# A change to a kernel

A Trainium2 kernel in raw Bass. Each change is traced through the code before it is run; then its result is given, and at the end why.

## The inputs

From the reference program:

~~~python
D_MODEL = 1024
BATCH = 1
SEQ = 128
DEPTH = 2
DEC_BATCH = 1
DEC_SEQ = 512
PAST_LEN = 256
GRID_W = 64
N_MIXERS = 2
N_GLA_LAYERS = (DEPTH + 1) // 2
N_DIFF_LAYERS = DEPTH // 2
GLA_HEADS = 4
GLA_DK = D_MODEL // 2 // GLA_HEADS
GLA_DV = D_MODEL // GLA_HEADS
GLA_HK = GLA_HEADS * GLA_DK
GLA_HV = GLA_HEADS * GLA_DV
GLA_RANK = 16
GLA_TAU = 16.0
GLA_CHUNK = 64
DIFF_HEADS = 8
DIFF_DH = D_MODEL // DIFF_HEADS // 2
DIFF_DV = 2 * DIFF_DH
ROPE_THETA = 10000.0
Q_BLOCK = 128
D_FF = (((8 * D_MODEL + 2) // 3 + 255) // 256) * 256
EPS = 1e-6
kernel_name = 'hybrid_gla_diffattn_diffusion_step'
_drawn_inputs = setup_inputs
def setup_inputs(seed: int = 0) -> dict:
    key = jax.random.key(seed)
    ks = iter(jax.random.split(key, 40))
    f32 = jnp.float32
    def nrm(shape, scale):
        return jax.random.normal(next(ks), shape, f32) * scale
    D = D_MODEL
    NG, ND = N_GLA_LAYERS, N_DIFF_LAYERS
    return {
        'x_prompt': nrm((BATCH, SEQ, D), 1.0),
        'x_sample': nrm((DEC_BATCH, DEC_SEQ, D), 1.0),
        'state_gla_fwd': nrm((DEC_BATCH, NG, GLA_HEADS, GLA_DK, GLA_DV), 1.0),
        'state_gla_bwd': nrm((DEC_BATCH, NG, GLA_HEADS, GLA_DK, GLA_DV), 1.0),
        'cache_diff_k': nrm((DEC_BATCH, ND, PAST_LEN, DIFF_HEADS, 2, DIFF_DH), 1.0),
        'cache_diff_v': nrm((DEC_BATCH, ND, PAST_LEN, DIFF_HEADS, DIFF_DV), 1.0),
        'c': nrm((DEC_BATCH, D), 1.0),
        'c_ctx': nrm((D,), 1.0),
        'w_ada': nrm((DEPTH, D, 6 * D), 0.5 * D ** -0.5),
        'b_ada': nrm((DEPTH, 6 * D), 0.01),
        'g_mix_norm': 1.0 + nrm((DEPTH, D), 0.02),
        'g_ffn_norm': 1.0 + nrm((DEPTH, D), 0.02),
        'w_gla_in': nrm((NG, D, 2 * GLA_HK + 2 * GLA_HV), D ** -0.5),
        'w_gla_g1': nrm((NG, 2, D, GLA_RANK), D ** -0.5),
        'w_gla_g2': nrm((NG, 2, GLA_RANK, GLA_HK), GLA_RANK ** -0.5),
        'b_gla_g': nrm((NG, 2, GLA_HK), 0.1),
        'g_gla_head': 1.0 + nrm((NG, GLA_DV), 0.02),
        'w_gla_out': nrm((NG, GLA_HV, D), GLA_HV ** -0.5),
        'w_diff_qkv': nrm((ND, D, 3 * D), D ** -0.5),
        'lam_q': nrm((ND, 2, DIFF_DH), 0.1),
        'lam_k': nrm((ND, 2, DIFF_DH), 0.1),
        'g_diff_head': 1.0 + nrm((ND, DIFF_DV), 0.02),
        'w_diff_out': nrm((ND, DIFF_HEADS * DIFF_DV, D), (DIFF_HEADS * DIFF_DV) ** -0.5),
        'w_ffn_gate': nrm((DEPTH, D, D_FF), D ** -0.5),
        'w_ffn_up': nrm((DEPTH, D, D_FF), D ** -0.5),
        'w_ffn_down': nrm((DEPTH, D_FF, D), D_FF ** -0.5),
        'g_final': 1.0 + nrm((D,), 0.02),
    }
def setup_inputs(seed=0):
    import zlib
    import numpy as np
    out = dict(_drawn_inputs(seed))
    spreads = {}
    factors = {'state_gla_fwd': 8.0,
     'state_gla_bwd': 8.0,
     'g_ffn_norm': 7.358,
     'g_gla_head': 8.0,
     'lam_k': 7.208,
     'g_diff_head': 64.0,
     'g_final': 7.78,
     'cache_diff_k': 3.278}
    for name, (base, spread) in spreads.items():
        noise = np.random.default_rng([zlib.crc32(name.encode()), seed]).standard_normal(out[name].shape)
        drawn = base * np.exp(spread * noise) if base else spread * noise
        out[name] = __import__('jax').numpy.asarray(drawn.astype(out[name].dtype))
    for name, factor in factors.items():
        out[name] = (out[name] * factor).astype(out[name].dtype)
    return out
~~~

## The kernel

This version passes the check below. Parts that the changes do not touch are left out, as marked.

~~~python
import math
from contextlib import ExitStack
import concourse.bass as bass
from concourse import mybir
F32 = mybir.dt.float32
F32R = mybir.dt.float32r
ALU = mybir.AluOpType
ACT = mybir.ActivationFunctionType
AX_X = mybir.AxisListType.X
P = 128
D = 1024
KD = D // P
# ... lines 13 to 18 left out
DEPTH = 2
GH, DK, DV = 4, 128, 256
RANK, TAU = 16, 16.0
CH = 64
NCH = T // CH
SCH = NS // CH
AH, DH = 8, 64
PAST = 256
KT = (PAST + T) // P
SK = PAST + NS
LAM_INIT = 0.8 - 0.6 * math.exp(-0.3)
FF = 2816
FT = FF // P
# ... lines 32 to 37 stand in the diff
FHALF = HT + 4
DIF_IN = FFN[0] + 2 * FHALF
DIF_OUT = DIF_IN + 3 * AH // 2
FFN[1] = DIF_OUT + 4
PAIRS = FFN[1] + 2 * FHALF
def head_unit(h, j):
    n = 3 * h + j
    return DIF_IN + n // 2, n % 2
def program(nc, x_prompt, x_sample, state_f, state_b, cache_k, cache_v, c, c_ctx, w_ada, b_ada, g_mix, g_ffn,
            w_in, w_g1, w_g2, b_g, g_head, w_out, w_qkv, lam_q, lam_k, g_dhead, w_dout, w_gate, w_up, w_down,
            g_final, consts, y_prompt, y_sample, new_f, new_b, new_k, new_v):
    ctx = ExitStack()
    with ctx:
# ... lines 51 to 53 left out
        def at(name, shape, dt, offset):
            n = 4
            for s in shape[1:]:
                n *= s
            assert offset + n <= nc.sbuf_usable_end, name
            return nc.alloc_sbuf_tensor_at(name, shape, dt, offset=offset), offset + n
        def keep(name, shape, dt=F32):
            t, cursor[0] = at(name, shape, dt, cursor[0])
            cursor[0] = (cursor[0] + 31) // 32 * 32
            return t
        def psum(name, shape):
            return ctx.enter_context(nc.psum_tensor(name, shape, F32))
        def sem(name):
            return ctx.enter_context(nc.semaphore(name))
        x = keep("x", [P, KD, T])
        h_at = cursor[0]
        h_hi = keep("h_hi", [P, KD, TW], F32R)
        h_lo = keep("h_lo", [P, KD, TW], F32R)
        raw_at, hi_at, lo_at = ([cursor[0] + (2 * i + s) * 4 * HT * P for s in range(2)] for i in range(3))
        w_raw = [keep(f"w_raw{s}", [P, HT * P]) for s in range(2)]
        w_hi = [keep(f"w_hi{s}", [P, HT * P], F32R) for s in range(2)]
        w_lo = [keep(f"w_lo{s}", [P, HT * P], F32R) for s in range(2)]
        ident = keep("ident", [P, P])
        ones = keep("ones", [P, P])
        mod_bias = keep("mod_bias", [P, 2 * 48])
# ... lines 79 to 86 stand in the diff
        a_raw = [keep(f"a_raw{s}", [P, 2, 512]) for s in range(4)]
        a_row = keep("a_row", [P, 512])
        area = cursor[0]
        def carve(start):
            here = [area + start]
            def take(name, shape, dt=F32):
# ... lines 93 to 98 stand in the diff
        o_buf = take("o_buf", [P, KD, T])
        take = carve(0)
        x_in = take("x_in", [P, NT, D])
        rows_a = take("rows_a", [2 * 48, P])
        rows_b = take("rows_b", [67, P])
        a_first_h, _ = at("a_first_h", [P, 5, 4 * 512], F32, h_at)
        take = carve(53 * KB)
        a_first_x = take("a_first_x", [P, KD - 5, 4 * 512])
        take = carve(20 * KB)
        sq_acc = take("sq_acc", [P, T])
        sq = [take(f"sq{s}", [P, T]) for s in range(2)]
        var = take("var", [P, T])
        rstd = take("rstd", [P, T])
# ... lines 112 to 115 left out
        take = carve(0)
# ... lines 117 to 120 left out
        take = carve(20 * KB)
        q_t = take("q_t", [P, T])
        k_t = take("k_t", [P, T])
        v_t = take("v_t", [P, T])
        v_tok = take("v_tok", [P, NT, DV])
        r_s = take("r_s", [P, 2, T])
        q_d = [take(f"q_d{d}", [P, T]) for d in range(2)]
        k_d = [take(f"k_d{d}", [P, T]) for d in range(2)]
        k_end = take("k_end", [P, NT, 2, DK])
        attn = take("attn", [P, T])
        state = take("state", [P, 2, 9, DV])
        state0 = take("state0", [P, 2, DV])
        za = [take(f"za{d}", [P, T]) for d in range(2)]
        zb = [take(f"zb{d}", [P, T]) for d in range(2)]
        o_tok = take("o_tok", [P, NT, DV])
        mask = take("mask", [P, 2, P])
# ... lines 137 to 147 stand in the diff
        o_f, o_sqr, o_var, o_inv = (take("o_f", [P, T]), take("o_sqr", [P, T]), take("o_var", [P, T]),
                                    take("o_inv", [P, T]))
        take = carve(43 * KB)
        q_hi = [take(f"q_hi{s}", [P, T], F32R) for s in range(2)]
        q_lo = [take(f"q_lo{s}", [P, T], F32R) for s in range(2)]
        kk_hi = [take(f"kk_hi{s}", [P, KT * P], F32R) for s in range(2)]
        kk_lo = [take(f"kk_lo{s}", [P, KT * P], F32R) for s in range(2)]
        vv = [take(f"vv{s}", [P, KT, P]) for s in range(2)]
        q_f, k_f, v_f = take("q_f", [P, T]), take("k_f", [P, T]), take("v_f", [P, T])
        wt = [take(f"wt{s}", [P, SK // P, 2 * P]) for s in range(2)]
        w_mapp, p1p = take("w_mapp", [P, P]), take("p1p", [P, P])
        stat = take("stat", [P, NT, 10])
        cos_t, sin_t = take("cos_t", [P, NS]), take("sin_t", [P, NS])
        rotated = [at(f"rotated{c}", [P, NS], F32, a_raw_at + 4 * NS * c)[0] for c in range(2)]
        roped = [at(f"roped{c}", [P, NS], F32, a_raw_at + 4 * NS * (2 + c))[0] for c in range(2)]
        def behind(unit_at, name, shape, dt=F32, skip=0):
            return at(name, shape, dt, unit_at + 4 * (KD + skip) * P)[0]
# ... lines 165 to 167 left out
        take = carve(0)
        y_tok = take("y_tok", [P, NT, D])
        take = carve(43 * KB)
# ... lines 171 to 175 left out
        misc = side[:, 1, :]
# ... lines 177 to 184 left out
        ada_mm, ada_row, ada_t, ada_mod = sem("ada_mm"), sem("ada_row"), sem("ada_t"), sem("ada_mod")
# ... lines 186 to 189 left out
        cond_zero, pick_ready = sem("cond_zero"), sem("pick_ready")
        rows_t, vecs_ready, cond_ready = sem("rows_t"), sem("vecs_ready"), sem("cond_ready")
# ... lines 192 to 226 left out
        def a_first(k):
            return a_first_h[:, k, :] if k < 5 else a_first_x[:, k - 5, :]
# ... lines 229 to 234 left out
        def step(h, name):
            if isinstance(h, int) and h == 0:
                return FIRST_STEPS.index(name)
            if isinstance(h, int) and h == GH:
# ... lines 239 to 256 left out
        buf2 = [work2, side[:, :, :], acc[1][:, :, :]]
        bufs = [b.rearrange("p b n -> p (b n)") for b in buf2]
        NB = len(bufs)
        turns_of = [(name, p + off) for p in range(-1, AH + 1) for name, off in RING if 0 <= p + off < AH]
        turn_no = {turn: i for i, turn in enumerate(turns_of)}
        buf_total = [len(range(b, len(turns_of), NB)) for b in range(NB)]
        def buf_of(h, name):
            return turn_no[name, h] % NB
        def count_of(h, name):
            return turn_no[name, h] // NB
        def live(h):
            return 0 <= h < AH
        ADA_TAIL = 16
        ADA_FFN = 17
# ... lines 271 to 276 stand in the diff
        @block.sync
        def _(sp):
            def load(pair, slot, src, kt=KD):
                if not (isinstance(pair, int) and pair == 0):
                    sp.wait_ge(lo_ready, unit(pair, slot) - 1)
                sp.dma_start(w_raw[slot][:, 0:kt * P].rearrange("p (k n) -> p k n", k=kt), src)\
                    .then_inc(raw_in[slot], 16)
            sp.dma_start(x_in[:, 0:NS // P, :], x_sample[0].rearrange("(t p) d -> p t d", p=P)).then_inc(x_land, 16)
            sp.dma_start(x_in[:, NS // P, :], x_prompt[0]).then_inc(x_land, 16)
            sp.dma_start(ident[:, :], consts[:, 0:P]).then_inc(const_in, 16)
            sp.dma_start(rows_b[51:59, :], c.rearrange("b (t p) -> (b t) p", p=P)).then_inc(row_in, 16)
            sp.dma_start(rows_b[59:67, :], c_ctx.rearrange("(t p) -> t p", p=P)).then_inc(row_in, 16)
            sp.dma_start(rows_b[0:16, :], g_mix.rearrange("l (t p) -> (l t) p", p=P)).then_inc(row_in, 16)
            sp.dma_start(rows_b[16:32, :], g_ffn.rearrange("l (t p) -> (l t) p", p=P)).then_inc(row_in, 16)
# ... lines 291 to 295 left out
            for k in range(KD):
                sp.dma_start(a_first(k), w_ada[0, k * P:(k + 1) * P, 0:4 * 512]).then_inc(a_first_in[k], 16)
# ... lines 298 to 308 left out
            def gla_head(h, first=False):
                if not first:
                    load(3 * h, 0, cols(w_in0, bass.ds(h * P, P)))
                    load(3 * h, 1, cols(w_in0, bass.ds(512 + h * P, P)))
                load(3 * h + 1, 0, cols(w_in0, bass.ds(1024 + h * DV, P)))
                load(3 * h + 1, 1, cols(w_in0, bass.ds(1024 + P + h * DV, P)))
                load(3 * h + 2, 0, cols(w_in0, bass.ds(2048 + h * DV, P)))
                load(3 * h + 2, 1, cols(w_in0, bass.ds(2048 + P + h * DV, P)))
# ... lines 317 to 319 left out
            def out_pairs(first, w):
                with sp.Fori(0, KD // 2) as i:
                    for s in range(2):
                        load(first + i, s, cols(w, bass.ds(i * 2 * P + s * P, P)))
            def ffn(layer):
                for half in range(2):
                    first = FFN[layer] + half * FHALF
                    with sp.Fori(0, HT) as i:
                        load(first + i, 0, cols(w_gate[layer], bass.ds(i * P + half * HT * P, P)))
                        load(first + i, 1, cols(w_up[layer], bass.ds(i * P + half * HT * P, P)))
                    down = w_down[layer, half * HT * P:(half + 1) * HT * P, :]
                    with sp.Fori(0, KD // 2) as i:
                        for s in range(2):
                            load(first + HT + i, s, cols(down, bass.ds(i * 2 * P + s * P, P), HT), HT)
# ... lines 334 to 355 left out
            with sp.Fori(1, KD // 2) as i:
                for s in range(2):
                    load(DIF_OUT + i, s, cols(w_dout0, bass.ds(i * 2 * P + s * P, P)))
# ... lines 359 to 369 left out
        def _(pool):
            def ada_block(b):
                layer = b // AB
                wl = w_ada[layer].rearrange("(k p) n -> p k n", p=P)
                for q in range(4):
                    if b > 4:
                        pool.wait_ge(ada_mm, 4 * b + q - 3)
                    pool.dma_start(a_raw[q][:, :, :], wl[:, 2 * q:2 * q + 2, bass.ds(b % AB * 512, 512)])\
# ... lines 378 to 381 left out
            for h in range(GH):
# ... lines 383 to 388 left out
                else:
                    pool.wait_ge(ada_mod, 4)
                pool.dma_start(state0[:, 0, :], state_f[0, 0, h]).then_inc(st_in, 16)
                pool.dma_start(state0[:, 1, :], state_b[0, 0, h]).then_inc(st_in, 16)
                if h >= 1:
                    for d, dst in ((0, new_f), (1, new_b)):
                        pool.wait_ge(st_upd, 2 * NDS * (h - 1) + NDS * (d + 1))
                        pool.dma_start(dst[0, 0, h - 1], state[:, d, 8, :]).then_inc(st_out[d], 16)
                for b in blocks[1:]:
                    ada_block(b)
            for d, dst in ((0, new_f), (1, new_b)):
                pool.wait_ge(st_upd, 2 * NDS * (GH - 1) + NDS * (d + 1))
                pool.dma_start(dst[0, 0, GH - 1], state[:, d, 8, :]).then_inc(st_out[d], 16)
            for b in range(ADA_TAIL, ADA_NORM2 + 1):
                ada_block(b)
            pool.wait_ge(unit_mm, unit(DIF_IN, 0))
            for dst, a in ((cos_t, 4 * P + T), (sin_t, 4 * P + T + NS)):
                pool.dma_start(dst[:, :], consts[:, a:a + dst.shape[1]]).then_inc(dif_in, 16)
# ... lines 407 to 437 left out
            ada_block(ADA_LAST)
# ... lines 439 to 443 left out
        def _(pe):
            def tile_products(slot, k, kt, hi, lo, out=None, more=0):
                out = acc[slot] if out is None else out
                for n, (w, a) in enumerate(((w_hi, hi), (w_hi, lo), (w_lo, hi))):
# ... lines 448 to 452 left out
            def gemm(pair, slot, kt, hi, lo, gaps={}, arrive=None, more=0, passed=False):
                pe.wait_ge(lo_ready, unit(pair, slot) + 1)
                if not (isinstance(pair, int) and pair == 0):
                    pe.wait_ge(acc_free[slot], pair)
                for k in range(kt):
                    if arrive:
                        arrive(k)
                    mm = tile_products(slot, k, kt, hi, lo, more=more)
# ... lines 461 to 467 left out
                pe.wait_ge(lo_ready, unit(pair, 1) + 1)
                for slot in range(2):
                    pe.wait_ge(acc_free[slot], pair)
                for k in range(KD):
                    arrive(k)
                    for slot in range(2):
                        mm = tile_products(slot, k, KD, h_hi_k, h_lo_k)
                        if k == KD - 1:
                            mm.then_inc(unit_mm, 1)
                    for f in gaps.get(k, ()):
                        f()
            def h_hi_k(k):
                return h_hi[:, k, :]
# ... lines 481 to 506 stand in the diff
                    mm = pe.matmul(out[:, 8 * j:8 * j + 8], a_row[:, j * P:(j + 1) * P], pick, start=True, stop=True)
                return mm
            pe.wait_ge(const_in, 16)
            pe.wait_ge(row_in, 16 * 9)
            pe.transpose(misc[:, 0:96], rows_a[:, :], ident[0:96, 0:96]).then_inc(rows_t, 1)
            pe.transpose(misc[:, 128:128 + 67], rows_b[:, :], ident[0:67, 0:67]).then_inc(rows_t, 1)
            def sum_squares(n):
                pe.wait_ge(sq_added, added_before(n + 1))
                parts = (sq_acc,) if n in LATE else (sq_acc, sq[(KD - 1) % 2])
                for part, squares in enumerate(parts):
                    if part:
                        pe.wait_ge(sq_ready, KD * (n + 1))
                    for s in range(2):
                        mm = pe.matmul(work2[:, s, 0:HALF], ones[:, :], squares[:, s * HALF:(s + 1) * HALF],
                                       start=(part == 0), stop=(part == len(parts) - 1))
                mm.then_inc(ss_mm, 1)
            def x_turn(k):
                if k >= 2:
                    pe.wait_ge(x_ready, 2 * (k - 1))
                for t in range(NT):
                    mm = pe.transpose(acc[k % 2][:, t // 4, (t % 4) * P:(t % 4 + 1) * P],
                                      x_in[:, t, k * P:(k + 1) * P], ident[:, :])
                mm.then_inc(x_tr, 1)
            def ada_first(k):
                if k == 0:
                    pe.wait_ge(cond_ready, 1)
# ... lines 533 to 539 stand in the diff
            pe.wait_ge(x_land, 32)
            for k in range(KD):
                x_turn(k)
                if 2 <= k < KD - 2:
                    ada_first(k - 2)
            pe.wait_ge(ones_set, 1)
            sum_squares(0)
            for k in range(KD - 4, KD):
                ada_first(k)
            pe.wait_ge(ada_row, 4)
            turn_first(acc[1][:, 0, :]).then_inc(ada_t, 4)
            def gates(h, d, name):
                if not (isinstance(h, int) and h == 0 and d == 0):
# ... lines 553 to 559 left out
            def five(h, name, pieces):
                pe.wait_ge(work_free, step(h, name))
                for t in range(NT):
                    mm = pe.transpose(work_t[:, t * P:(t + 1) * P], pieces(t), ident[:, :])
# ... lines 564 to 589 left out
            def outputs(h, part):
# ... lines 591 to 594 left out
                for t in (range(4) if part == 0 else (4,)):
                    r = t % 4
                    inter = [(d, cc) for d in range(2) for cc in range(2) if state_in(d, 2 * t + cc) is not None]
                    pe.matmul(work[:, r, :], attn[:, t * P:(t + 1) * P], v_tok[:, t, :], start=True, stop=False,
                              skip_group_check=True)
                    for i, (d, cc) in enumerate(inter):
                        mm = pe.matmul(work[cc * CH:(cc + 1) * CH, r, :],
                                       q_d[d][:, t * P + cc * CH:t * P + (cc + 1) * CH],
                                       state_in(d, 2 * t + cc), start=False, stop=(i == len(inter) - 1),
                                       skip_group_check=True)
# ... lines 605 to 621 left out
            def gla_head(h):
                first = isinstance(h, int) and h == 0
# ... lines 624 to 668 left out
            ada_block(ADA_TAIL)
# ... lines 670 to 672 left out
            ada_turn(ADA_TAIL)
# ... lines 674 to 687 left out
            def ffn(layer, n, beside=None, blocks=({}, {})):
                for half in range(2):
# ... lines 690 to 693 left out
                    if half == 0:
                        pe.wait_ge(sh_lo, LATE[n] + 1)
                        up(0, ({6: [lambda: sum_squares(n)]},
                               {2: [lambda: ada_block(beside)], 6: [lambda: ada_turn(beside)]} if beside else {}),
# ... lines 698 to 720 left out
            ada_whole(ADA_NORM2)
            def begin(h, name):
# ... lines 723 to 725 left out
                elif b == 1:
                    pe.wait_ge(ada_mod, ADA_NORM2 + 1)
# ... lines 728 to 762 left out
            def turn(h, name, tiles):
                out = begin(h, name)
                for t, tile in enumerate(tiles):
                    mm = pe.transpose(out[:, t * P:(t + 1) * P], tile, ident[:, :])
# ... lines 767 to 873 left out
            ada_block(ADA_LAST)
            out_steps(0, KD - 1, KD)
            ada_turn(ADA_LAST)
# ... lines 877 to 880 left out
            for k in range(KD):
# ... lines 882 to 884 left out
                for t in range(NT):
                    mm = pe.transpose(acc[k % 2][:, t // 4, (t % 4) * P:(t % 4 + 1) * P], y_t[k % 2][:, t * P:(t + 1) * P],
                                      ident[:, :])
                mm.then_inc(y_mm, 1)
        @block.scalar
        def _(act):
            def split_hi(pair, slot, kt=KD):
                act.wait_ge(raw_in[slot], 16 * (pair + 1))
                if not (isinstance(pair, int) and pair == 0):
                    act.wait_ge(unit_mm, unit(pair, slot) - 1)
                act.activation(w_hi[slot][:, 0:kt * P], w_raw[slot][:, 0:kt * P], ACT.Copy).then_inc(hi_ready, 1)
# ... lines 896 to 911 left out
                act.activation(y, y, ACT.Exp, scale=-0.5).then_inc(y0_ready, 1)
            def modulate(n):
                l, part = n // 2, n % 2
                act.wait_ge(gain_ready, 2 * (n + 1))
                for k in range(KD):
                    sh = l * 48 + (3 * part) * 8 + k
                    act.wait_ge(xn_ready, KD * WHOLE[n] + k + 1)
                    if k >= 2:
                        act.wait_ge(h_ready, KD * n + k - 1)
                    act.activation(h_f[k % 2][:, 0:NS], x_n[k % 2][:, 0:NS], ACT.Identity,
                                   bias=mods[:, sh, 0:1], scale=gain[:, n, 0, k:k + 1]).then_inc(hf_ready, 1)
                    act.activation(h_f[k % 2][:, NS:T], x_n[k % 2][:, NS:T], ACT.Identity,
                                   bias=mods[:, sh, 1:2], scale=gain[:, n, 1, k:k + 1]).then_inc(hf_ready, 1)
# ... lines 925 to 936 stand in the diff
                act.activation(x[:, k, NS:T], acc[k % 2][:, 1, 0:NP], ACT.Copy).then_inc(x_ready, 1)
                squares(0, k, lambda: act.wait_ge(x_ready, 2 * k + 2))
            norm_inv_sqrt(0, 0)
            split_hi(0, 0)
            act.wait_ge(g1_in, 16 * 2)
            act.activation(g1_hi[:, :, :], g1_raw[:, :, :], ACT.Copy).then_inc(g1h, 1)
            modulate(0)
            act.wait_ge(zero_set, 2)
            act.wait_ge(g1_mm, 1)
            act.activation(z1[0:2 * RANK, :].rearrange("p (s n) -> p s n", s=2), acc[1][0:2 * RANK, :, 0:HALF],
                           ACT.Copy).then_inc(z1_ready, 1)
            def gate_logs(h, d, name):
                i = 2 * h + d
                act.wait_ge(work_mm, step(h, name) + 1)
                if not (isinstance(h, int) and h == 0):
                    act.wait_ge(work_mm, step(h - 1, ("Tf", "Tb")[d]) + 1)
                act.activation(za[d][:, :].rearrange("p (s n) -> p s n", s=2), work2[:, :, 0:HALF], ACT.Identity,
                               bias=vecs[:, bias_col(h, d)]).then_inc(work_free, 1)
# ... lines 955 to 959 left out
                act.activation(zb[d][:, :], zb[d][:, :], ACT.Ln, bias=1.0).then_inc(z_step, 1)
# ... lines 961 to 967 left out
            def read_acc(pair, slot, dst, func, src=None):
                src = acc[slot] if src is None else src
                act.wait_ge(unit_mm, unit(pair, slot) + 1)
                return act.activation(dst.rearrange("p (s n) -> p s n", s=2), src[:, :, 0:HALF], func)\
                    .then_inc(acc_free[slot], 1)
            def k_end_read(h, d, name):
                act.wait_ge(work_mm, step(h, name) + 1)
                if isinstance(h, int) and h == 0 and d == 0:
                    act.wait_ge(zero_set, 3)
                for cc in range(2):
                    rows = slice(cc * CH, (cc + 1) * CH)
                    op = act.activation(k_end[rows, :, cc, :], work_t[rows, :].rearrange("p (t n) -> p t n", t=NT),
                                        ACT.Copy)
                op.then_inc(work_free, 1)
            def o_squares(h, part):
                act.wait_ge(work_free, step(h, "Oa" if part == 0 else "Ob") + 1)
                for t in (range(4) if part == 0 else (4,)):
                    if NT * (h - 1) + t:
                        act.wait_ge(o_sq, NT * (h - 1) + t)
                    act.activation(sq_dump[:, :], o_tok[:, t, :], ACT.Square, accum_out=small[:, t:t + 1])\
# ... lines 988 to 993 left out
            def gla_head(h):
                first = isinstance(h, int) and h == 0
# ... lines 996 to 1004 left out
                read_acc(p, 0, q_t[:, :], ACT.Copy)
# ... lines 1006 to 1012 left out
                read_acc(p, 1, k_t[:, :], ACT.Copy)
# ... lines 1014 to 1017 left out
                read_acc(p + 1, 0, v_t[:, :], ACT.Copy)
# ... lines 1019 to 1022 left out
                read_acc(p + 1, 1, v_t[:, :], ACT.Copy)
# ... lines 1024 to 1028 left out
                read_acc(p + 2, 0, r_s[:, 0, :], ACT.Silu)
                read_acc(p + 2, 1, r_s[:, 1, :], ACT.Silu)
# ... lines 1031 to 1033 left out
            def first_o_hi(k, name):
                act.wait_ge(work_free, step(k // 2 + 1, name) + 1)
                act.activation(h_hi[:, k, 0:T], o_buf[:, k, :], ACT.Copy).then_inc(oh_ready, 1)
# ... lines 1037 to 1043 left out
            ada_rows(ADA_TAIL)
            first_o_hi(KD - 2, "OT0")
            first_o_hi(KD - 1, "OT1")
            def scaled_hi(n, k, first):
# ... lines 1048 to 1053 left out
                act.activation(h_hi[:, k, 0:NS], x[:, k, 0:NS], ACT.Copy, scale=gain[:, n, 0, k:k + 1])
                act.activation(h_hi[:, k, NS:T], x[:, k, NS:T], ACT.Copy, scale=gain[:, n, 1, k:k + 1]).then_inc(hh_ready, 1)
            def projection(first, n, begun=False):
# ... lines 1057 to 1068 left out
                act.activation(h_hi[:, :, T:T + 2], mods[:, sh:sh + KD, :], ACT.Copy).then_inc(sh_hi, 1)
# ... lines 1070 to 1076 left out
            def ffn(layer, n, m, last_split, beside=None, blocks=({}, {})):
                for half in range(2):
                    first = FFN[layer] + half * FHALF
                    done = HT * (2 * layer + half)
                    def up(i, last, before=None, after=None):
# ... lines 1082 to 1087 left out
                        for a, b, v in ((0, NS, 0), (NS, T, 1)):
                            op = act.activation(silu_g[:, a:b], gate_n[:, a:b], ACT.Silu, bias=shift_w[:, 0, v:v + 1])
                        op.then_inc(silu_ready, 1)
                        act.wait_ge(hidf_ready, done + i + 1)
                        act.activation(hid_hi[:, bass.ds(i, 1), :].rearrange("p a n -> p (a n)"), hid_f[:, :],
                                       ACT.Copy).then_inc(hidh_ready, 1)
# ... lines 1094 to 1097 left out
                    if half == 0:
# ... lines 1099 to 1101 left out
                        def power():
                            act.wait_ge(ln_ready, m + 1)
                            act.activation(rstd[:, :], rstd[:, :], ACT.Exp, scale=-0.5).then_inc(y0_ready, 1)
                            if beside:
                                ada_rows(beside)
# ... lines 1107 to 1134 left out
            ada_rows(ADA_NORM2)
# ... lines 1136 to 1146 left out
            def unit_read(h, j):
# ... lines 1148 to 1159 left out
                dst, src = (q_f, k_f, v_f)[j], acc[1 if h == 0 and j == 1 else 0]
                act.activation(dst[:, :].rearrange("p (s n) -> p s n", s=2), src[:, :, 0:HALF], ACT.Copy,
                               scale=-DH ** -0.5 if j == 0 else 1.0).then_inc(acc_free[slot], 1)
            def v_copy(h):
# ... lines 1164 to 1169 left out
                free(act.activation(vv[h % 2][:, 2:, :].rearrange("p t n -> p (t n)"), out[:, 0:T], ACT.Copy), h, "VT")
            def past_hi(h):
# ... lines 1172 to 1174 left out
                act.activation(kk_hi[h % 2][:, 0:PAST], out[:, 0:PAST], ACT.Copy).then_inc(kc_hi, 1)
            def q_hi_part(h):
# ... lines 1177 to 1179 left out
                act.activation(q_hi[h % 2][:, :], q_f[:, :], ACT.Copy).then_inc(qs_hi, 1)
            def k_hi_part(h):
# ... lines 1182 to 1184 left out
                act.activation(kk_hi[h % 2][:, PAST:], k_f[:, :], ACT.Copy).then_inc(ks_hi, 1)
            def exps(h, q, m):
# ... lines 1187 to 1195 left out
                free(act.activation((w_map, p1)[m][q % 2][:, :], bufs[buf_of(h, name)][:, 0:SK], ACT.Exp,
                                    bias=stat[:, q, m:m + 1], scale=-1.0, accum_out=stat[:, q, 4 + m:5 + m]), h, name)
            def prompt_exps(h):
# ... lines 1199 to 1204 left out
                for m in range(2):
                    op = act.activation((w_mapp, p1p)[m][:, :], buf2[buf_of(h, "SP")][:, m, 0:P], ACT.Exp,
                                        bias=stat[:, 4, m:m + 1], scale=-1.0, accum_out=stat[:, 4, 4 + m:5 + m])
                free(op, h, "SP")
            def scaled(h, q):
# ... lines 1210 to 1213 left out
                act.activation(w[:, :], w[:, :], ACT.Copy, scale=stat[:, q, 6:7]).then_inc(t_ready[q], 1)
            def w_read(h, q):
# ... lines 1216 to 1218 left out
                op = act.activation(wt[q // 2][:, :, (q % 2) * P:(q % 2 + 1) * P],
                                    out[:, 0:SK].rearrange("p (t n) -> p t n", n=P), ACT.Copy)
                if q:
                    free(op, h, f"T{q}")
            def prompt_w_read(h):
                if not live(h):
                    return
                free(act.activation(wtp[:, :], done(h, "T0")[:, SK:SK + P], ACT.Copy), h, "T0")
            def o_read(h, pp):
# ... lines 1228 to 1232 left out
                op = act.activation(o_f[:, 2 * pp * P:2 * (pp + 1) * P], out[:, 0:2 * P], ACT.Copy)
                if pp:
                    op = act.activation(o_f[:, NS:T], out[:, 512:512 + P], ACT.Copy)
# ... lines 1236 to 1252 left out
            def o_hi(k):
                act.wait_ge(ob_ready, k + 1)
                act.wait_ge(unit_mm, unit(DIF_OUT, 0))
                act.activation(h_hi[:, k, 0:T], o_buf[:, k, :], ACT.Copy).then_inc(oh_ready, 1)
# ... lines 1257 to 1304 left out
            ada_rows(ADA_LAST)
# ... lines 1306 to 1308 left out
            for k in range(KD):
                act.wait_ge(y_mm, k + 1)
                act.activation(y_tok[:, 0:NS // P, k * P:(k + 1) * P],
                               acc[k % 2][:, 0, :].rearrange("p (t n) -> p t n", n=P), ACT.Copy).then_inc(y_copied, 1)
                act.activation(y_tok[:, NS // P, k * P:(k + 1) * P], acc[k % 2][:, 1, 0:P], ACT.Copy)\
                    .then_inc(y_copied, 1)
        @block.vector
        def _(dve):
# ... lines 1317 to 1320 left out
            def add_squares(n, k):
# ... lines 1322 to 1326 left out
                dve.tensor_tensor(sq_acc[:, :], sq_acc[:, :], sq[k % 2][:, :], ALU.add).then_inc(sq_added, 1)
            def variance(n, v):
                dve.wait_ge(ss_mm, n + 1)
                dve.tensor_scalar(v.rearrange("p (s n) -> p s n", s=2), work2[:, :, 0:HALF], 1.0 / D, EPS,
                                  ALU.mult, ALU.add).then_inc(var_ready, 1)
            def newton_step(m, v, y, t):
# ... lines 1333 to 1338 left out
                dve.scalar_tensor_tensor(out=y, in0=t, scalar=1.5, in1=y, op0=ALU.add, op1=ALU.mult)\
                    .then_inc(newton, 1)
            def mods_ready(blocks):
                dve.wait_ge(ada_mod, blocks)
            def gains(n):
# ... lines 1344 to 1347 left out
                for v in range(2):
                    dve.scalar_tensor_tensor(out=gain[:, n, v, :], in0=mods[:, sc:sc + KD, v], scalar=1.0,
                                             in1=vecs[:, g0:g0 + KD], op0=ALU.add, op1=ALU.mult)\
                        .then_inc(gain_ready, 1)
            def x_norm(n, m, k):
                dve.wait_ge(newton, 3 * m + 3)
                if k >= 2:
                    dve.wait_ge(hf_ready, 2 * (KD * WHOLE[n] + k - 1))
                dve.tensor_tensor(x_n[k % 2][:, :], x[:, k, :], rstd[:, :], ALU.mult).then_inc(xn_ready, 1)
            def modulate(n, m, begun=0):
                for k in range(KD + 1):
                    if begun <= k < KD:
                        x_norm(n, m, k)
                    if k >= 1:
                        dve.wait_ge(hh_ready, KD * n + k)
# ... lines 1363 to 1373 stand in the diff
            dve.tensor_copy(mod_bias[:, :], misc[:, 0:96]).then_inc(vecs_ready, 1)
            dve.tensor_copy(vecs[:, :], misc[:, 128:128 + 67]).then_inc(vecs_ready, 1)
            for k in range(1, KD):
# ... lines 1377 to 1383 stand in the diff
            dve.wait_ge(g1h, 1)
            dve.tensor_tensor(g1_lo[:, :, :], g1_raw[:, :, :], g1_hi[:, :, :].bitcast(F32), ALU.subtract)\
                .then_inc(g1l, 1)
            dve.wait_ge(ada_mm, 16)
            dve.tensor_copy(a_row[:, :], misc).then_inc(ada_row, 4)
            for k in range(2):
                x_norm(0, 0, k)
            dve.wait_ge(ada_t, 4)
            for b in range(4):
                dve.tensor_tensor(mods[:, 4 * b:4 * b + 4, :],
                                  acc[1][:, 0, 0:32].rearrange("p (j b v) -> p b j v", b=4, v=2)[:, b],
                                  mod_bias[:, 4 * b:4 * b + 4].unsqueeze(2).to_broadcast([P, 4, 2]), ALU.add).then_inc(ada_mod, 1)
            gains(0)
            modulate(0, 0, 2)
            def log_decay(h, d):
# ... lines 1399 to 1405 left out
                src, dst = (za[d][:, :], zb[d][:, :]) if d == 0 else (za[d][:, ::-1], zb[d][:, ::-1])
                dve.tensor_tensor_scan(dst, chunk_mask[:, :], src, 0.0, ALU.mult, ALU.add).then_inc(scanned, 1)
            def decayed(h, d):
# ... lines 1409 to 1412 left out
                if not (isinstance(h, int) and h == 0):
# ... lines 1414 to 1421 left out
                dve.tensor_tensor(za[d][:, :].rearrange("p (n c) -> p n c", c=CH),
                                  k_d[d][:, :].rearrange("p (n c) -> p n c", c=CH),
                                  decay[:, d, :].unsqueeze(2).to_broadcast([P, NCH, CH]), ALU.mult)\
                    .then_inc(ke_ready, 1)
            def masked(h, d, name):
                dve.wait_ge(work_mm, step(h, name) + 1)
                dst = attn if d == 0 else zb[1]
                dve.tensor_tensor(dst[:, :].rearrange("p (t n) -> p t n", t=NT),
                                  work_t.rearrange("p (t n) -> p t n", t=NT),
                                  mask[:, d, :].unsqueeze(1).to_broadcast([P, NT, P]), ALU.mult)\
# ... lines 1432 to 1435 left out
                dve.tensor_tensor(attn[:, :], attn[:, :], zb[1][:, :], ALU.add).then_inc(attn_ready, 1)
# ... lines 1437 to 1440 left out
            def states(h, d, between={}):
# ... lines 1442 to 1444 left out
                for i, n in enumerate((DS_F, DS_B)[d]):
# ... lines 1446 to 1450 left out
                    else:
                        if number:
                            dve.wait_ge(st_upd, number)
                        dve.scalar_tensor_tensor(out=state_out(d, n), in0=before, scalar=decay[:, d, n:n + 1],
                                                 in1=spare[:, i % 2, :], op0=ALU.mult, op1=ALU.add)\
# ... lines 1456 to 1463 left out
            def o_norm(h):
# ... lines 1465 to 1467 left out
                dve.tensor_scalar(v, small[:, 0:NT], 1.0 / DV, EPS, ALU.mult, ALU.add).then_inc(on_step, 1)
# ... lines 1469 to 1474 left out
                dve.scalar_tensor_tensor(out=y, in0=t, scalar=1.5, in1=y, op0=ALU.add, op1=ALU.mult)\
# ... lines 1476 to 1480 left out
            def o_gate(h, j, name):
# ... lines 1482 to 1485 left out
                dve.scalar_tensor_tensor(out=o_buf[:, 2 * g + j, :], in0=work_t, scalar=vecs[:, G_GH + j:G_GH + j + 1],
                                         in1=r_s[:, j, :], op0=ALU.mult, op1=ALU.mult).then_inc(work_free, 1)
            def gla_head(h):
# ... lines 1489 to 1503 left out
                ada_mods(blocks[0])
# ... lines 1505 to 1512 left out
                ada_mods(blocks[1])
# ... lines 1514 to 1519 left out
                ada_mods(blocks[2])
# ... lines 1521 to 1538 left out
            def add_to_x(pair, slot, k, part):
                dve.wait_ge(unit_mm, unit(pair, slot) + 1)
                g = part * 8 + k
                one = bass.ds(g, 1) if not isinstance(g, int) else slice(g, g + 1)
                xk = x[:, k, :] if isinstance(k, int) else x[:, bass.ds(k, 1), :].rearrange("p a n -> p (a n)")
                for half, lo, hi, v in ((0, 0, HALF, 0), (1, HALF, NS, 0), (1, NS, T, 1)):
                    op = dve.scalar_tensor_tensor(out=xk[:, lo:hi],
                                                  in0=acc[slot][:, half, lo - half * HALF:hi - half * HALF],
                                                  scalar=mods[:, one, v], in1=xk[:, lo:hi],
                                                  op0=ALU.mult, op1=ALU.add)
                op.then_inc(acc_free[slot], 1)
            def scaled_lo(n, k):
                dve.wait_ge(hh_ready, KD * n + k + 1)
                for a, b, v in ((0, NS, 0), (NS, T, 1)):
                    op = dve.scalar_tensor_tensor(out=h_lo[:, k, a:b], in0=x[:, k, a:b], scalar=gain[:, n, v, k:k + 1],
                                                  in1=h_hi[:, k, a:b].bitcast(F32), op0=ALU.mult, op1=ALU.subtract)
                op.then_inc(h_ready, 1)
            def projection(first, l, n, beside=None, begun=False):
                gains(n)
                last = KD // 2 - 1
                def add(k):
                    add_to_x(first + k // 2, k % 2, k, l * 6 + 2)
                for i in range(last):
                    if not (begun and i == 0):
                        split_lo(first + i, 1)
                    split_lo(first + i + 1, 0)
                    if i == 0:
                        mods_ready(AB * l + 6)
                    for s in range(2):
                        add(2 * i + s)
                        add_squares(n, 2 * i + s)
                    if beside and i == 0:
                        ada_mods(beside)
                split_lo(first + last, 1)
                dve.wait_ge(sh_hi, LATE[n] + 1)
                sh = l * 48 + 24
                dve.tensor_tensor(h_lo[:, :, T:T + 2], mods[:, sh:sh + KD, :], h_hi[:, :, T:T + 2].bitcast(F32), ALU.subtract)\
                    .then_inc(sh_lo, 1)
                add(KD - 2)
                split_lo(first + last + 1, 0)
                for k in range(KD - 1):
                    scaled_lo(n, k)
                add_squares(n, KD - 2)
                add(KD - 1)
                split_lo(first + last + 1, 1)
                scaled_lo(n, KD - 1)
                add_squares(n, KD - 1)
            def ffn(layer, n, m, last_split, beside=None, blocks=({}, {})):
                for half in range(2):
                    first = FFN[layer] + half * FHALF
                    done = HT * (2 * layer + half)
                    def unscaled(i, slot, dst):
                        dve.wait_ge(unit_mm, unit(first + i, slot) + 1)
                        dve.tensor_copy(shift_w[:, slot, :], acc[slot][:, 1, HALF:HALF + 2])
                        dve.tensor_tensor(dst[:, :].rearrange("p (s n) -> p s n", s=2), acc[slot][:, :, 0:HALF],
                                          rstd[:, :].rearrange("p (s n) -> p s n", s=2), ALU.mult).then_inc(acc_free[slot], 1)
                    def first_up():
# ... lines 1596 to 1600 left out
                        if beside:
                            ada_mods(beside)
                        unscaled(0, 1, up_n)
                        finish(0)
                    def finish(i):
                        dve.wait_ge(acc_free[1], first + i + 1)
                        dve.wait_ge(silu_ready, done + i + 1)
                        for a, b, v in ((0, NS, 0), (NS, T, 1)):
                            op = dve.scalar_tensor_tensor(out=hid_f[:, a:b], in0=up_n[:, a:b], scalar=shift_w[:, 1, v:v + 1],
                                                          in1=silu_g[:, a:b], op0=ALU.add, op1=ALU.mult)
# ... lines 1611 to 1613 left out
                        dst = hid_lo[:, bass.ds(i, 1), :].rearrange("p a n -> p (a n)")
                        up_part = hid_hi[:, bass.ds(i, 1), :].rearrange("p a n -> p (a n)").bitcast(F32)
                        dve.tensor_tensor(dst, hid_f[:, :], up_part, ALU.subtract).then_inc(hidl_ready, 1)
                    def up(i, last, b=None):
# ... lines 1618 to 1620 left out
                        if b:
                            ada_mods(b)
# ... lines 1623 to 1649 left out
            projection(GLA_OUT, 0, 1, ADA_TAIL, begun=True)
# ... lines 1651 to 1653 left out
            ada_mods(ADA_NORM2)
# ... lines 1655 to 1662 left out
            dve.tensor_reduce(small[:, 32:34], lam_in[:, 0, :].rearrange("p (m d) -> p m d", m=2), AX_X, ALU.add)\
                .then_inc(lam_step, 1)
            dve.tensor_scalar(small[:, 36:37], vecs[:, G_DH:G_DH + 1], 1.0 - LAM_INIT, None, ALU.mult)\
# ... lines 1666 to 1692 left out
            def rope_add(h, c):
# ... lines 1694 to 1696 left out
                dve.tensor_tensor((q_f, k_f)[c][:, 0:NS], roped[c][:, :], rotated[c][:, :], ALU.add)\
# ... lines 1698 to 1724 left out
            def maxima(h, q, m):
                if not live(h):
                    return
                dve.tensor_reduce(stat[:, q, m:m + 1], done(h, f"S{q}{m}")[:, 0:SK], AX_X, ALU.min)\
                    .then_inc(mx_done[q][m], 1)
            def prompt_maxima(h):
# ... lines 1731 to 1733 left out
                dve.tensor_reduce(stat[:, 4, 0:2], buf2[buf_of(h, "SP")][:, :, 0:P], AX_X, ALU.min).then_inc(mxp_done, 1)
# ... lines 1735 to 1742 left out
            def combine(h, q):
# ... lines 1744 to 1748 left out
                dve.scalar_tensor_tensor(out=w[:, :], in0=p[:, :], scalar=stat[:, q, 8:9], in1=w[:, :],
                                         op0=ALU.mult, op1=ALU.add).then_inc(w_ready[q], 1)
            def o_variance(h):
# ... lines 1752 to 1754 left out
                free(dve.tensor_scalar(o_var[:, :].rearrange("p (s n) -> p s n", s=2), buf2[buf_of(h, "SS")][:, :, 0:HALF],
                                       1.0 / (2 * DH), EPS, ALU.mult, ALU.add), h, "SS")
# ... lines 1757 to 1819 left out
            ada_mods(ADA_LAST)
# ... lines 1821 to 1825 left out
            for k in range(KD):
                if k >= 2:
                    dve.wait_ge(y_mm, k - 1)
                dve.scalar_tensor_tensor(out=y_t[k % 2][:, :], in0=x[:, k, :], scalar=vecs[:, G_FIN + k:G_FIN + k + 1],
# ... lines 1830 to 1833 left out
_OUTS = [(1, NP, D), (1, NS, D), (1, 1, GH, DK, DV), (1, 1, GH, DK, DV), (1, 1, NP, AH, 2, DH), (1, 1, NP, AH, 2 * DH)]
# ... lines 1835 to 1867 left out
~~~

## The check

Each version is built for the chip and then run in the instruction-level simulator with its race detector on. The run must end, and the outputs must be finite and agree with the reference within bounds. A version can fail by a data race, a semaphore race, a deadlock, NaN or inf, wrong values, a read of memory that it has not written, or a refusal by the build. The simulator fills memory that was never written with NaN and refuses most reads of bytes that still belong to an earlier tile.

## Change 1, to the kernel above

~~~diff
--- before.py
+++ after.py
@@ -32,6 +32,7 @@
 HT = FT // 2
 AB = 12
 CG = 32
+CW = 24
 GLA_IN = 0
 GLA_OUT = GLA_IN + 3 * GH
 FFN = [GLA_OUT + 4, 0]
@@ -79,8 +80,8 @@
         vecs = keep("vecs", [P, 67])
         mods = keep("mods", [P, 2 * 48, 2])
         gain = keep("gain", [P, 4, 2, KD])
-        cond = keep("cond", [P, KD, CG])
-        row_pick = keep("row_pick", [P, 2])
+        cond = keep("cond", [P, KD, CG + CW])
+        row_pick = keep("row_pick", [P, CG])
         lam_neg = keep("lam_neg", [P, 1])
         small = keep("small", [P, 64])
         a_raw_at = cursor[0]
@@ -93,6 +94,7 @@
                 t, here[0] = at(name, shape, dt, here[0])
                 here[0] = (here[0] + 31) // 32 * 32
                 return t
+            take.here = here
             return take
         G_MIX, G_FFN, G_FIN, B_G, G_GH, G_DH, C_S, C_P = 0, 16, 32, 40, 48, 50, 51, 59
         take = carve(0)
@@ -137,11 +139,12 @@
         chunk_mask = take("chunk_mask", [P, T])
         z1 = take("z1", [P, T])
         g2 = take("g2", [P, 2, 512])
+        g1_at = take.here[0]
         g1_raw = take("g1_raw", [P, KD, 2 * RANK])
         g1_hi = take("g1_hi", [P, KD, 2 * RANK], F32R)
         g1_lo = take("g1_lo", [P, KD, 2 * RANK], F32R)
         decay = take("decay", [P, 2, NCH])
-        sq_dump = take("sq_dump", [P, DV])
+        sq_dump, _ = at("sq_dump", [P, DV], F32, g1_at)
         take = carve(20 * KB)
         w_map = [take(f"w_map{s}", [P, SK]) for s in range(2)]
         p1 = [take(f"p1{s}", [P, SK]) for s in range(2)]
@@ -271,6 +274,13 @@
         ADA_UP = [{3: 18, 6: 19}, {0: 20, 4: 21}]
         ADA_NORM2 = 22
         ADA_LAST = 23
+        ADA_GROUPS = [(4, ADA_TAIL), (ADA_TAIL + 1, ADA_NORM2), (ADA_LAST, ADA_LAST)]
+        def ada_group(b):
+            return next((lo, hi) for lo, hi in ADA_GROUPS if lo <= b <= hi)
+        def ada_ends(b):
+            return ada_group(b)[1] == b
+        def cond_at(k, place):
+            return cond[:, k, CW - 2 * place:CW - 2 * place + CG]
         def ada_blocks_of(h):
             return [4 + 3 * h + j for j in range(3)]
         block = ctx.enter_context(nc.Block())
@@ -481,26 +491,29 @@
             def h_lo_k(k):
                 return h_lo[:, k, :]
             def ada_sums(b, out):
+                lo, hi = ada_group(b)
                 for q in range(4):
                     pe.wait_ge(a_in[q], 16 * (b - 3))
                 for j in range(2):
                     for q in range(4):
-                        mm = pe.matmul(out[q * CG:(q + 1) * CG, 0:512], cond[:, 2 * q + j, :], a_raw[q][:, j, :],
-                                       start=(j == 0), stop=(j == 1))
+                        mm = pe.matmul(out[q * CG:(q + 1) * CG, 0:512], cond_at(2 * q + j, b - lo), a_raw[q][:, j, :],
+                                       start=(b == lo and j == 0), stop=(b == hi and j == 1), skip_group_check=True)
                 return mm
             def ada_block(b):
-                pe.wait_ge(ada_mod, b)
+                if ada_group(b)[0] == b:
+                    pe.wait_ge(ada_mod, b)
                 ada_sums(b, misc).then_inc(ada_mm, 4)
             def ada_turn(b):
+                if not ada_ends(b):
+                    return
                 pe.wait_ge(ada_row, b + 1)
-                if b == 4:
-                    pe.wait_ge(pick_ready, 1)
-                turn_sums(misc).then_inc(ada_t, 1)
-            def turn_sums(out):
+                pe.wait_ge(pick_ready, 1)
+                lo, hi = ada_group(b)
+                n = 2 * (hi + 1 - lo)
                 for j in range(4):
-                    mm = pe.matmul(out[:, 2 * j:2 * j + 2], a_row[:, j * P:(j + 1) * P], row_pick[:, :],
+                    mm = pe.matmul(misc[:, n * j:n * (j + 1)], a_row[:, j * P:(j + 1) * P], row_pick[:, 0:n],
                                    start=True, stop=True)
-                return mm
+                mm.then_inc(ada_t, n // 2)
             def turn_first(out):
                 pick = ident[:, :].rearrange("p (b r) -> p b r", r=CG)[:, :, 0:2]
                 for j in range(4):
@@ -533,7 +546,7 @@
                     pe.wait_ge(vecs_ready, 2)
                 pe.wait_ge(a_first_in[k], 16)
                 for b in range(4):
-                    mm = pe.matmul(misc[b * CG:(b + 1) * CG, :], cond[:, k, :], a_first(k)[:, b * 512:(b + 1) * 512],
+                    mm = pe.matmul(misc[b * CG:(b + 1) * CG, :], cond_at(k, 0), a_first(k)[:, b * 512:(b + 1) * 512],
                                    start=(k == 0), stop=(k == KD - 1))
                 if k == KD - 1:
                     mm.then_inc(ada_mm, 16)
@@ -925,12 +938,14 @@
                     act.wait_ge(hf_ready, 2 * (KD * WHOLE[n] + k + 1))
                     act.activation(h_hi[:, k, 0:T], h_f[k % 2][:, :], ACT.Copy).then_inc(hh_ready, 1)
             def ada_rows(b):
+                if not ada_ends(b):
+                    return
                 act.wait_ge(ada_mm, 4 * b + 4)
-                act.activation(a_row[:, :], misc, ACT.Copy).then_inc(ada_row, 1)
+                act.activation(a_row[:, :], misc, ACT.Copy).then_inc(ada_row, b + 1 - ada_group(b)[0])
             act.wait_ge(vecs_ready, 2)
             act.wait_ge(cond_zero, 1)
-            act.activation(cond[:, :, 0], vecs[:, C_S:C_S + KD], ACT.Silu)
-            act.activation(cond[:, :, 1], vecs[:, C_P:C_P + KD], ACT.Silu).then_inc(cond_ready, 1)
+            act.activation(cond[:, :, CW], vecs[:, C_S:C_S + KD], ACT.Silu)
+            act.activation(cond[:, :, CW + 1], vecs[:, C_P:C_P + KD], ACT.Silu).then_inc(cond_ready, 1)
             for k in range(KD):
                 act.wait_ge(x_tr, k + 1)
                 act.activation(x[:, k, 0:NS], acc[k % 2][:, 0, :], ACT.Copy).then_inc(x_ready, 1)
@@ -1363,11 +1378,15 @@
                         dve.tensor_tensor(h_lo[:, k - 1, 0:T], h_f[(k - 1) % 2][:, :], h_hi[:, k - 1, 0:T].bitcast(F32),
                                           ALU.subtract).then_inc(h_ready, 1)
             def ada_mods(b):
-                dve.wait_ge(ada_t, b + 1)
-                dst = mods[:, 4 * b:4 * b + 4, :] if isinstance(b, int) else mods[:, bass.ds(4 * b, 4), :]
-                bias = mod_bias[:, 4 * b:4 * b + 4] if isinstance(b, int) else mod_bias[:, bass.ds(4 * b, 4)]
-                dve.tensor_tensor(dst, misc[:, 0:8].rearrange("p (j v) -> p j v", v=2),
-                                  bias.unsqueeze(2).to_broadcast([P, 4, 2]), ALU.add).then_inc(ada_mod, 1)
+                if not ada_ends(b):
+                    return
+                lo, hi = ada_group(b)
+                n = hi + 1 - lo
+                dve.wait_ge(ada_t, hi + 1)
+                dve.tensor_tensor(mods[:, 4 * lo:4 * hi + 4, :].rearrange("p (b j) v -> p b j v", j=4),
+                                  misc[:, 0:8 * n].rearrange("p (j b v) -> p b j v", j=4, v=2),
+                                  mod_bias[:, 4 * lo:4 * hi + 4].rearrange("p (b j) -> p b j", j=4).unsqueeze(3)
+                                  .to_broadcast([P, n, 4, 2]), ALU.add).then_inc(ada_mod, n)
             dve.memset(cond[:, :, :], 0.0).then_inc(cond_zero, 1)
             dve.memset(ones[:, :], 1.0).then_inc(ones_set, 1)
             dve.wait_ge(rows_t, 2)
@@ -1377,7 +1396,7 @@
                 add_squares(0, k)
             variance(0, var[:, :])
             dve.wait_ge(const_in, 16)
-            dve.tensor_reduce(row_pick[:, :], ident[:, :].rearrange("p (q r) -> p r q", r=CG)[:, 0:2, :], AX_X, ALU.add)\
+            dve.tensor_reduce(row_pick[:, :], ident[:, :].rearrange("p (q r) -> p r q", r=CG), AX_X, ALU.add)\
                 .then_inc(pick_ready, 1)
             newton_step(0, var[:, :], rstd[:, :], sq[0][:, :])
             split_lo(0, 0)
~~~

### Trace

1. The hunks in order.
- `CW = 24` is a new constant.
- `cond` grows from [P, 8, 32] to [P, 8, 56] and `row_pick` from [P, 2] to [P, 32].
- `take.here` exposes the cursor, and `sq_dump` moves onto `g1_raw`'s bytes.
- `ADA_GROUPS` is [(4, 16), (17, 22), (23, 23)], with helpers `ada_group`, `ada_ends` and `cond_at`.
- On PE, `ada_sums` accumulates a whole group in `misc` (bank `side[:, 1, :]`). `ada_block` waits only at a group's start. `ada_turn` works only at a group's end and adds n // 2 to `ada_t`.
- `ada_first` uses `cond_at(k, 0)`.
- On ACT, `ada_rows` acts only at a group's end and adds the group's size to `ada_row`. The Silu writes go to columns 24 and 25.
- On DVE, `ada_mods` acts only at a group's end and adds n to `ada_mod`. `row_pick` is reduced over all 32 r.

2. Do the `cond` windows place the rows correctly? `cond_at(k, place)` starts at 24 - 2·place and is 32 wide. Place 0 is 24:56, with the data in window columns 0 and 1. Place 6 is 12:44, with data at 12 and 13. Place 12 is 0:32, with data at 24 and 25. The end 24 + 32 = 56 is exactly the width. The memset covers `cond[:, :, :]`, ACT waits `cond_zero` before writing, and PE's first use waits `cond_ready`. Block b therefore contributes to rows 2(b - lo) and the next of each quadrant, and zeros elsewhere. `ada_first` sees the same column contents as before.

3. Does PSUM accumulation hold over thirteen blocks? For b = 4, j = 0 each q writes its own 32 partitions with `start=True`. The Trainium skill's PSUM page says the first-matmul flag clears bits over the bank in the written quadrants only, so q = 1 does not clear q = 0. For j = 1 and for b = 5 to 16, `start` is False and the product adds. Any other writer of `misc` between blocks 4 and 16 would break this. The printed lines put the `rows_a` and `rows_b` transposes and `ada_first` there, all before the group. The omitted GLA lines cannot be checked.

4. Do the turn and the column orders agree? Group 4..16 gives n = 26 on PE. The four matmuls write `misc[:, 26*j:26*(j+1)]`, 104 columns in all. `row_pick[:, r]` sums the four identity blocks, so it picks row r of every quadrant, and 26 ≤ 32. DVE reads `misc[:, 0:104]` as (j b v) with b = 13, which matches. The destination `mods[:, 16:68, :]` as (b j) v and the bias viewed as (b j) both have shape [P, 13, 4, 2]. The three free dimensions fit a compute operand, and only one tensor input is in PSUM.

5. Do the producer-side counts agree? `ada_row` is 4 after the first blocks, then 4 + 13 = 17, and `ada_turn(16)` waits for 17. `ada_t` is 4, then 17, and `ada_mods(16)` waits for 17. `ada_mm` still gains 4 per block, 68 after block 16, and `ada_rows(16)` waits 68. The pool's `wait_ge(ada_mm, 4 * b + q - 3)` still depends only on PE blocks, which now run without waiting on `ada_mod` except at a group's start. The group 17..22 start waits `ada_mod` 17, which equals 4 + 13. These totals match at the group ends.

6. What about consumers in the middle of a group? `ada_mod` starts with four increments of 1 from the `for b in range(4)` loop, so it is 4. In the heads DVE calls `ada_mods(blocks[0])`, `ada_mods(blocks[1])` and `ada_mods(blocks[2])`. For h = 0 these are 4, 5, 6; for h = 1 they are 7, 8, 9; for h = 3 they are 13, 14, 15. `ada_ends(b)` is true only for 16, 22 and 23, so all twelve calls return without an instruction. After the four heads `ada_mod` is still 4, where it used to be 16.

7. DVE then runs `projection(GLA_OUT, 0, 1, ADA_TAIL, begun=True)`. With `last = 3`, trip i = 0 skips the split already begun, issues `split_lo(first + 1, 0)`, and then runs `mods_ready(AB * l + 6)`, which is `dve.wait_ge(ada_mod, 6)`. The adds that follow read `mods[:, one, v]` at g = 16 onward, written by blocks 4 and 5. Only after both adds does the code reach `if beside and i == 0: ada_mods(beside)`, the call with b = 16.

8. Can anything raise `ada_mod` from 4 to 6 before that? The printed increments of `ada_mod` are the first-block loop and `ada_mods`, both on DVE. `ada_mods(16)` stands later in the same DVE stream, and the DVE stream is in order. PE and ACT can finish block 16's sums, rows and turn, but they only raise `ada_mm`, `ada_row` and `ada_t`. DVE therefore waits on an increment that its own later instruction must make. The omitted wait lines in `gains(1)`, which reads columns 32 to 39 (blocks 8 and 9), could stop DVE a few instructions sooner, with the same result. No schedule avoids the wait.

9. Is there an earlier failure from space? `cond` adds 768 B per partition, and `row_pick` goes from 8 B rounded to 32 B up to 128 B, so `area` rises by 864 B. The GLA carve gives back 1024 B because `sq_dump` leaves its end, a net fall of 160 B there. The other carves move up by 864 B; their totals depend on omitted lines.

10. Is the `sq_dump` overlap safe? `g1_raw` is 8·32·4 = 1024 B, and `sq_dump` is 256·4 = 1024 B, so it covers `g1_raw` exactly and leaves `g1_hi` and `g1_lo` untouched. The last reader of `g1_raw` is DVE's `g1_lo` subtract, which signals `g1l`. ACT waits `g1_mm` before the heads, and `g1_mm` counts the products that use `g1_lo`; PE's own wait on `g1l` is in omitted lines. The printed chain points to order.

11. Does the later group have the same shape? Group 17..22 ends at `ada_mods(ADA_NORM2)`, and layer 1's gate needs blocks 16 and 17, which are only used afterwards. That part looks sound but is never reached.

12. Weighing: layout, accumulation and end-of-group counts agree. The consumer side does not, since layer 0's gate blocks 4 and 5 are now published with block 16, whose publication sits behind `mods_ready(6)` on the same engine. Missing space in a carve and a foreign write to `misc` are only possibilities. The stall is certain, so the run is forecast to hang with DVE waiting for `ada_mod` at 6 or more while it holds 4.

Verdict before the run: it deadlocks (chance of passing: 3 in 100).

### Result

The version deadlocked.

~~~text
DeadlockException: Deadlock detected!
simulate(): machine quiescent with 8 timeline(s) still parked — deadlock:
  Core 0: DVE waits for an instruction of its own.
  The program has branches, so an instruction said to be still to come may never run.
  Core 0: DVE is stuck at I-12552 (TensorScalarPtr, kernel.py:1364): ada_mod (Sem122) is 4 and must be >= 10. DVE I-12569 (TensorTensor, kernel.py:1386) would add 13, but comes 13 instructions after this wait, on the same engine; 2 more instructions would add to it.
  Core 0: ACT is stuck at I-10432 (EventSemaphore, just before kernel.py:914): acc_free0 (Sem105) is 12 and must be >= 13. DVE I-12560 (TensorScalarPtr, kernel.py:1564) would add 1, but comes 6 instructions after I-12552, where DVE is stuck; 62 more instructions would add to it.
  Core 0: PL is stuck at I-824 (DMACopy, kernel.py:387): ada_mm (Sem119) is 68 and must be >= 69. PE I-3496 (Matmult, kernel.py:499) would add 4, but comes 279 instructions after I-3199, where PE is stuck; 6 more instructions would add to it.
  Core 0: PE is stuck at I-3199 (EventSemaphore, just before kernel.py:459): lo_ready (Sem103) is 26 and must be >= 27. DVE I-12555 (TensorTensor, kernel.py:1334) would add 1, but comes 2 instructions after I-12552, where DVE is stuck; 123 more instructions would add to it.
  Core 0: SP is stuck at I-14405 (FusedRegOps, just before kernel.py:292): lo_ready (Sem103) is 26 and must be >= 27. DVE I-12555 (TensorTensor, kernel.py:1334) would add 1, but comes 2
~~~

## Trying a fix

Steps 6 to 8 found this. The message's `ada_mod` 4 against 10 is likely `gains(1)`, step 8's earlier stop. The increment of 13 is `ada_mods(16)`, later on DVE. ACT, PL, PE and SP follow; SP's line is cut. Closing the group at block 15 publishes inside head 3.

~~~diff
--- before.py
+++ after.py
@@ -275,5 +275,5 @@
         ADA_NORM2 = 22
         ADA_LAST = 23
-        ADA_GROUPS = [(4, ADA_TAIL), (ADA_TAIL + 1, ADA_NORM2), (ADA_LAST, ADA_LAST)]
+        ADA_GROUPS = [(4, ADA_TAIL - 1), (ADA_TAIL, ADA_TAIL), (ADA_TAIL + 1, ADA_NORM2), (ADA_LAST, ADA_LAST)]
         def ada_group(b):
             return next((lo, hi) for lo, hi in ADA_GROUPS if lo <= b <= hi)
~~~

`ada_mods(15)` adds 12, so `ada_mod` is 16 before `projection` needs 10 and 6. `ada_row` and `ada_t` also reach 16; block 16 then takes each to 17, as the next group expects. Space is unchanged. The risks are an unseen write to `misc` during an open group, a left-out wait inside a head, and ordering that the removed per-block waits once supplied. The totals agree, so passing is more likely than not. Chance of passing: 77 in 100.

The patched version passed the check.

The pass confirms that closing the group at block 15 removes the stall, and with it that the left-out head code of PE and ACT serves block 15. Values and races hold in the simulator; the patched version was not run on a chip. It cures the fault. It gives up a little merging: block 16 gets its own row copy, turn and publication. Starting the next group at `ADA_TAIL` might keep three groups, but no run tested that.

## Why change 1 failed

The deciding rule comes from the code and the message: an engine cannot meet its wait with its own later instruction. Before the change, `ada_mods` published each of blocks 4 to 15 during the heads, so every `ada_mod` count that layer 0's `projection` waits for was already there.

A chip run (not run) would hang too: the Trainium skill's PSUM page calls VectorE's queue strict FIFO, and its page on debugging hangs lists unsatisfiable semaphore waits as a cause.

The trace in hindsight. Steps 6 and 8 decided it, and both hold.

Step 7 gives the order of the code in trip i = 0, but not how far DVE gets: it leaves out the call `gains(n)` before the loop. DVE stops there, in `gains(1)`, and reaches neither `split_lo(first + 1, 0)` nor `mods_ready(AB * l + 6)`. Step 12's "sits behind `mods_ready(6)`" is true of the code order, but it names a later wait than the one that stopped DVE: the first blocked need is blocks 8 and 9, not gate blocks 4 and 5. Step 8 had allowed for the earlier stop.

The other counts recompute: 17, 68, 104 columns, 864 B and 160 B. The build's acceptance settles step 9's space doubt. Steps 3 and 10 rested partly on left-out lines. The patched version keeps the accumulation, over blocks 4 to 15, and the `sq_dump` overlap, and it passes.

To carry over. When per-block semaphore publications are merged into one at the end of a group, list every wait for an intermediate count, including waits inside helpers called first, and check the merged publication against each. It must stand before every such wait on its own engine, and it must not depend on anything that stands behind such a wait on another engine.
